# A change to a kernel

A Trainium2 kernel in Tile. Each change is traced through the code before it is run; then its result is given, and at the end why.

## The inputs

From the reference program:

~~~python
D_MODEL = 1024
BATCH = 1
SEQ = 512
DEPTH = 1
N_ATTN_HEADS = 8
HEAD_DIM = 64
D_ATTN = N_ATTN_HEADS * HEAD_DIM
MOBA_BLOCK = 256
MOBA_TOPK = 3
MOBA_QUERY_CHUNK = 32
SSM_GROUP = 16
D_SSM = D_MODEL - D_ATTN
N_SSM_GROUPS = D_SSM // SSM_GROUP
SSM_STATE = 64
DT_MIN = 1e-3
DT_MAX = 1e-1
D_MIX = D_ATTN + D_SSM
D_IN = 3 * D_ATTN + D_SSM
D_FF = 256 * ((8 * D_MODEL // 3 + 255) // 256)
RMS_EPS = 1e-6
NEG_INF = -1e30
kernel_name = 'hymba_moba_s5_macaron_layer'
_first_inputs = setup_inputs
_narrow_inputs = setup_inputs
~~~

The reference program's inputs, by name, type and shape:

~~~text
x: float32 [1, 512, 1024]
ffn1_pre_g: float32 [1, 1024]
ffn1_w_gate: float32 [1, 1024, 2816]
ffn1_w_up: float32 [1, 1024, 2816]
ffn1_w_down: float32 [1, 2816, 1024]
ffn1_post_g: float32 [1, 1024]
mix_pre_g: float32 [1, 1024]
w_in: float32 [1, 1024, 2048]
lam_re: float32 [1, 32, 64]
lam_im: float32 [1, 32, 64]
log_dt: float32 [1, 32]
b_re: float32 [1, 32, 64, 16]
b_im: float32 [1, 32, 64, 16]
c_re: float32 [1, 32, 16, 64]
c_im: float32 [1, 32, 16, 64]
d_skip: float32 [1, 32, 16]
w_glu: float32 [1, 512, 512]
b_glu: float32 [1, 512]
attn_out_g: float32 [1, 512]
ssm_out_g: float32 [1, 512]
w_out: float32 [1, 1024, 1024]
mix_post_g: float32 [1, 1024]
ffn2_pre_g: float32 [1, 1024]
ffn2_w_gate: float32 [1, 1024, 2816]
ffn2_w_up: float32 [1, 1024, 2816]
ffn2_w_down: float32 [1, 2816, 1024]
ffn2_post_g: float32 [1, 1024]
~~~

## The kernel

This version passes the check below. Parts that the changes do not touch are left out, as marked.

~~~python
import math
from contextlib import ExitStack
import numpy as np
import concourse.bass as bass
import concourse.tile as tile
from concourse import mybir
F32 = mybir.dt.float32
F32R = mybir.dt.float32r
AF = mybir.ActivationFunctionType
OP = mybir.AluOpType
AX = mybir.AxisListType
PSUM = bass.MemoryType.PSUM
P = 128
S = 512
D = 1024
F = 2816
NF = F // P
NK = D // P
EPS = 1e-6
H = 256
class Core:
    def __init__(self, tc, ctx):
        self.tc = tc
        self.nc = nc = tc.nc
        self.ctx = ctx
        self.const = ctx.enter_context(tc.tile_pool(name="const", bufs=1))
        self.ps = ctx.enter_context(tc.tile_pool(name="ps", bufs=8, space=PSUM))
        self.wk = ctx.enter_context(tc.tile_pool(name="wk", bufs=1))
        self.wp = ctx.enter_context(tc.tile_pool(name="wp", bufs=4))
        self.ident = self.const.tile([P, P], F32, name="ident")
        self.h = [self.const.tile([P, D], F32, name=f"h{t}") for t in range(4)]
        self.xh = self.const.tile([P, NK, S], F32R, name="xh")
        self.xl = self.const.tile([P, NK, S], F32R, name="xl")
        self.mhalf = self.const.tile([P, 1], F32, name="mhalf")
        nc.vector.memset(self.mhalf, -0.5)
        self.n = 0
    def bank(self, name):
        self.n += 1
        return self.ps.tile([P, 512], F32, tag="ps", name=f"{name}_{self.n}")
    def small(self, name, w=1):
        self.n += 1
        return self.wk.tile([P, w], F32, tag=f"sm{w}", bufs=16 if w == 1 else 8, name=f"{name}_{self.n}")
    def rsqrt(self, ss, add):
        v, rs = self.small("v"), self.small("rs")
        if ss.shape[1] == 2:
            self.nc.vector.scalar_tensor_tensor(v, ss[:, 0:1], add, ss[:, 1:2], op0=OP.add, op1=OP.add)
        else:
            self.nc.vector.tensor_reduce(v, ss, AX.X, OP.add)
            self.nc.vector.tensor_scalar(v, v, add, None, op0=OP.add)
        self.nc.gpsimd.tensor_tensor(rs, v, self.mhalf, OP.pow)
        return rs
    def t512(self, name):
        self.n += 1
        return self.wk.tile([P, 512], F32, tag="t512", bufs=6, name=f"{name}_{self.n}")
    def gain(self, row, scale=None):
        nc = self.nc
        self.n += 1
        g = self.wk.tile([P, D], F32, tag="g", bufs=2, name=f"g_{self.n}")
        self.tc.keep_in_program_order(nc.sync.dma_start(g, row.partition_broadcast(P)))
        if scale is not None:
            nc.vector.tensor_scalar(g, g, scale, None, op0=OP.mult)
        return g
    def load(self, src, w=1024):
        self.n += 1
        raw = self.wp.tile([P, 1024], F32, tag="w0", bufs=3, name=f"w0_{self.n}")[:, :w]
        self.nc.sync.dma_start(raw, src)
        return raw
    def weight(self, src, w=1024, raw=None, pool=None, eng=None):
        nc = self.nc
        if raw is None:
            raw = self.load(src, w)
        self.n += 1
        hi, lo = ((pool or self.wp).tile([P, 1024], F32R, tag=f"w{i}", name=f"w{i}_{self.n}")[:, :w] for i in (1, 2))
        nc.scalar.activation(hi, raw, AF.Copy)
        (eng or nc.vector).tensor_tensor(lo, raw, hi.bitcast(F32), OP.subtract)
        return hi, lo
    def pre_norm(self, t, g, on_dve=False):
        nc = self.nc
        ss = self.small("ss", 2)
        xn = [self.t512("xn") for _ in range(2)]
        with self.tc.high_priority(PRIO):
            for q in range(2):
                src = self.h[t][:, 512 * q:512 * q + 512]
                if on_dve:
                    nc.vector.tensor_tensor_reduce(xn[q], src, src, 1.0, 0.0, OP.mult, OP.add, ss[:, q:q + 1])
                else:
                    nc.scalar.activation(xn[q], src, AF.Square, accum_out=ss[:, q:q + 1])
            rs = self.rsqrt(ss, D * EPS)
            for q in range(2):
                c = slice(512 * q, 512 * q + 512)
                nc.vector.scalar_tensor_tensor(xn[q], self.h[t][:, c], rs, g[q] if isinstance(g, list) else g[:, c],
                                               op0=OP.mult, op1=OP.mult)
        def transposes():
            with self.tc.high_priority(PRIO):
                for q in range(2):
                    self.turn(t, q, xn[q])
        return transposes
    def turn(self, t, q, xn):
        nc = self.nc
        pt = self.bank("tp")
        for j in range(4):
            nc.tensor.transpose(pt[:, j * P:(j + 1) * P], xn[:, j * P:(j + 1) * P], self.ident)
        p3 = pt.rearrange("p (k c) -> p k c", k=4)
        hi, lo = (x[:, 4 * q:4 * q + 4, t * P:(t + 1) * P] for x in (self.xh, self.xl))
        nc.scalar.activation(hi, p3, AF.Copy)
        nc.vector.tensor_tensor(lo, p3, hi.bitcast(F32), OP.subtract)
    def mm3(self, out, ah, al, bh, bl, first, last):
        nc = self.nc
        nc.tensor.matmul(out, ah, bh, start=first, stop=False)
        nc.tensor.matmul(out, ah, bl, start=False, stop=False)
        nc.tensor.matmul(out, al, bh, start=False, stop=last)
    def proj_T(self, units, out, cols, ks=range(NK)):
        hi, lo = units
        c0, c1 = cols
        for k in ks:
            self.mm3(out[:, c0:c1], hi[:, k * P:(k + 1) * P], lo[:, k * P:(k + 1) * P],
                     self.xh[:, k, c0:c1], self.xl[:, k, c0:c1], k == 0, k == NK - 1)
    def halves(self, units, hooks):
        for half in range(2):
            for i, (u, pb) in enumerate(units):
                self.proj_T(u, pb, (half * H, half * H + H))
                if half == 0:
                    for f in hooks.get(i, ()):
                        f()
    def open_ffn(self, ctx, tab):
        def pool(name, c, bufs=1):
            self.n += 1
            return c.enter_context(self.tc.tile_pool(name=f"{name}_{self.n}", bufs=bufs, reuse_waits="tile"))
        self.hid = pool("hida", ctx)
        below, low, self.top = ExitStack(), ExitStack(), ExitStack()
        self.xsum = pool("xsum", below)
        self.filler = None
        if tab is not None:
            self.filler = tab.steps(pool("tab", self.top), self.nc.vector)
        def drain():
            for _ in self.filler or ():
                pass
            self.filler = None
            self.top.close()
            self.top = ExitStack()
        def first():
            drain()
            self.late = pool("hidb", low).tile([P, NF - HALF_F, S], F32, name=f"late_{self.n}")
            self.sum = pool("sum", self.top)
        def second():
            drain()
            p = pool("split", self.top, 3)
            if tab is not None:
                self.filler = tab.rest(pool("rest", self.top), self.xsum, self.nc.vector)
            return p
        def third():
            drain()
            low.close()
            below.close()
            return pool("last", self.top, LAST)
        self.open_first, self.open_second, self.open_third = first, second, third
    def ring(self, tag, n, dt):
        base = 3 if tag == "w0" else 4
        i = self.turns[tag] = self.turns.get(tag, -1) + 1
        self.n += 1
        own = i % (base + n) < base
        return (self.wp if own else self.sum).tile([P, 1024], dt, tag=tag, bufs=base if own else n, name=f"{tag}_{self.n}")
    def parts(self, src):
        nc = self.nc
        hi, lo = self.ring("w1", 1, F32R), self.ring("w2", 1, F32R)
        nc.scalar.activation(hi, src, AF.Copy)
        nc.vector.tensor_tensor(lo, src, hi.bitcast(F32), OP.subtract)
        return hi, lo
    def input_sums(self):
        nc = self.nc
        v = nc.vector
        self.n += 1
        tt = [self.xsum.tile([P, 2, 4, H], F32R, tag=f"t{i}", name=f"t{i}_{self.n}") for i in (1, 2, 4)]
        tt = [(t[:, 0], t[:, 1]) for t in tt]
        def at(x, a, b, r):
            return x[:, 4 * a + 2 * r:4 * a + 2 * r + 2, H * b:H * b + H]
        def whole(a, b, r):
            f = self.t512("b").rearrange("p (k c) -> p k c", k=2)
            v.tensor_tensor(f, at(self.xh, a, b, r).bitcast(F32), at(self.xl, a, b, r).bitcast(F32), OP.add)
            return f
        def sub(f, g, hi, lo):
            v.tensor_tensor(f, f, g, OP.subtract)
            nc.scalar.activation(hi, f, AF.Copy)
            v.tensor_tensor(lo, f, hi.bitcast(F32), OP.subtract)
        for r in range(2):
            t1, t2, t4 = ([x[:, 2 * r:2 * r + 2] for x in t] for t in tt)
            b11, b12 = whole(0, 0, r), whole(0, 1, r)
            sub(b12, b11, *t1)
            b22 = whole(1, 1, r)
            sub(b22, b12, *t2)
            b21 = whole(1, 0, r)
            sub(b21, b22, *t4)
        def third():
            for r in range(2):
                b22, b12 = whole(1, 1, r), whole(0, 1, r)
                sub(b22, b12, at(self.xh, 0, 1, r), at(self.xl, 0, 1, r))
        x = (self.xh, self.xl)
        return third, {1: (*x, 0, 0), 2: (*x, 4, 0), 3: (*x, 4, H), 7: (*x, 0, H),
                       5: (*tt[0], 0, 0), 6: (*tt[1], 0, 0), 4: (*tt[2], 0, 0)}
    def weight_sums(self, raws, spare):
        nc = self.nc
        v = nc.vector
        p, r = slice(0, 512), slice(512, 1024)
        w = [{} for _ in raws]
        for d, (ra, rb) in zip(w, raws):
            a = self.parts(ra)
            d[1], d[2] = (*a, 0), (*a, 4)
        for d, (ra, rb), s1 in zip(w, raws, spare):
            self.n += 1
            x = [self.sum.tile([P, 512], F32R, tag=f"s1{j}", bufs=2, name=f"s1{j}_{self.n}") for j in "hl"]
            v.tensor_tensor(s1, rb[:, p], rb[:, r], OP.add)
            nc.scalar.activation(x[0], s1, AF.Copy)
            v.tensor_tensor(x[1], s1, x[0].bitcast(F32), OP.subtract)
            d[5] = (*x, 0)
        for d, (ra, rb), s1 in zip(w, raws, spare):
            v.tensor_tensor(rb[:, p], ra[:, p], rb[:, p], OP.subtract)
            v.tensor_tensor(ra[:, p], s1, ra[:, p], OP.subtract)
            v.tensor_tensor(ra[:, r], ra[:, r], ra[:, p], OP.subtract)
            c = self.parts(ra)
            d[6], d[3] = (*c, 0), (*c, 4)
        for d, (ra, rb) in zip(w, raws):
            b = self.parts(rb)
            d[7], d[4] = (*b, 0), (*b, 4)
        return w
    def pairs(self, wgu, f0, hidden, sums, done):
        nc = self.nc
        v = nc.vector
        self.turns = {}
        lo, hi = slice(0, H), slice(H, 512)
        banks = [[self.bank(n) for n in ("c11", "c21", "c12", "p5")] for m in range(2)]
        for m in range(2):
            for i in (1, 2):
                nc.tensor.matmul(banks[m][i][:, lo], self.xh[:, 0, :P], self.xh[:, 0, lo], start=True, stop=True)
        third, x = sums
        for fa in range(f0, NF, 2):
# ... lines 236 to 243 left out
            def product(m, i, out, first, last):
                ah, al, ka = w[m][i]
                bh, bl, kb, c = x[i]
                for k in range(4):
                    s = slice((ka + k) * P, (ka + k + 1) * P)
                    t = slice(c, c + H)
                    for n, (l, r) in enumerate(((ah, bh), (ah, bl), (al, bh))):
                        nc.tensor.matmul(out, l[:, s], r[:, kb + k, t], start=first and k == 0 and n == 0,
                                         stop=last and k == 3 and n == 2, skip_group_check=True)
            p5, c22 = [None, None], [None, None]
            for i in (1, 5, 6, 2, 7, 3, 4):
                for m in range(2):
                    c11, c21, c12, tmp = (b[:, lo] for b in banks[m])
                    product(m, i, {1: c11, 2: c11, 5: tmp, 3: c12}.get(i, c21), i in (1, 5), i in (5, 2, 3, 4))
                    with self.tc.high_priority(PRIO):
                        if i == 1:
                            nc.scalar.activation(c21, c11, AF.Copy)
                        elif i == 5:
                            p5[m] = self.t512("p5")[:, lo]
                            nc.scalar.activation(p5[m], tmp, AF.Copy)
                        elif i == 6:
                            v.tensor_tensor(c12, c21, p5[m], OP.add)
                        elif i == 7:
                            c22[m] = self.t512("c22")[:, lo]
                            v.tensor_tensor(c22[m], c21, p5[m], OP.add)
                if i in (2, 7, 3, 4):
                    f, h = {2: (0, 0), 7: (1, 1), 3: (0, 1), 4: (1, 0)}[i]
                    src = c22 if i == 7 else [banks[m][{2: 0, 3: 2, 4: 1}[i]][:, lo] for m in range(2)]
                    done(fa + f, h, *src)
    def ffn(self, wgu, wd, gains, tail, hooks, first, direct, store=None):
        nc = self.nc
        hidden, gpost, pools, sums = [], [], [], []
        def evac(f, pg, pu):
            sg = self.t512("sg")
            h = self.hid.tile([P, S], F32, name=f"h{f}_{self.n}", tag=f"h{f}")
            nc.scalar.activation(sg, pg, AF.Silu)
            nc.vector.tensor_tensor(h, sg, pu, OP.mult)
            hidden.append(h)
            if f == 3:
                gpost.extend(gains())
            for _ in range(STEPS.get(f, 0)):
                next(self.filler or iter(()), None)
            if f == max(1, direct - 3):
                sums.append(self.input_sums())
            if f == direct - 2:
                self.open_first()
        NS = 2
        us = [(u, self.bank("gu")) for u in first]
        self.halves(us, hooks)
        for f in range(NS):
            evac(f, us[2 * f][1], us[2 * f + 1][1])
        for f in range(NS, direct):
            ug, uu = self.weight(wgu[f, 0]), self.weight(wgu[f, 1])
            pg, pu = self.bank("pg"), self.bank("pu")
            self.proj_T(ug, pg, (0, S))
            self.proj_T(uu, pu, (0, S))
            evac(f, pg, pu)
        hidden.extend(self.hid.tile([P, S], F32, name=f"h{f}_{self.n}", tag=f"h{f}") for f in range(direct, HALF_F))
        hidden.extend(self.late[:, f] for f in range(NF - HALF_F))
        def done(f, half, pg, pu):
            sg = self.t512("sg")[:, :H]
            c = slice(half * H, half * H + H)
            nc.scalar.activation(sg, pg, AF.Silu)
            nc.vector.tensor_tensor(hidden[f][:, c], sg, pu, OP.mult)
        self.pairs(wgu, direct, hidden, sums[0], done)
        pools.append(self.open_second())
        def split(k, pool, bufs):
            hi, lo = (pool.tile([P, S], F32R, tag=f"s{j}", bufs=bufs, name=f"s{j}_{self.n}") for j in "hl")
            nc.scalar.activation(hi, hidden[k], AF.Copy)
            nc.vector.tensor_tensor(lo, hidden[k], hi.bitcast(F32), OP.subtract)
            return hi, lo
        def mm(t, d, k, a, w):
            c = slice(d * 512, (d + 1) * 512)
            self.mm3(acc[t][d], a[0][:, t * P:(t + 1) * P], a[1][:, t * P:(t + 1) * P], w[0][:, c], w[1][:, c],
                     k == order[0], k == order[-1])
        order = [*range(HALF_F, NF), *range(HALF_F)]
        acc = [[self.bank("d") for d in range(2)] for t in range(4)]
        held = []
        for i, k in enumerate(order):
            if i == NF - HALF_F:
                pools.append(self.open_third())
            last = i >= NF - LAST
            a = split(k, pools[-1], 3 if len(pools) == 1 else LAST + 2)
# ... lines 327 to 353 left out
        left = []
# ... lines 355 to 363 left out
LAST = 5
DIRECT1 = 8
STEPS = {1: 1, 2: 1, 3: 2, 4: 2, 5: 4}
DIRECT2 = 4
PRIO = 400
HALF_F = 11
def lay_gate_up(wg, wu):
    def one(w):
        return w.reshape(NK, P, NF, P).transpose(2, 1, 0, 3).reshape(NF, P, NK * P)
    return np.ascontiguousarray(np.stack([one(wg), one(wu)], axis=1))
DRAM = bass.MemoryType.DRAM
E32 = float(np.float32(math.e))
EDEL = math.log(math.e) - math.log(E32)
MAGIC = 12582912.0
# ... lines 378 to 380 left out
PIF = 3.1415925
def cmul(eng, ore, oim, ar, ai, br, bi, t1, t2):
    eng.tensor_tensor(t1, ar, br, OP.mult)
    eng.tensor_tensor(t2, ai, bi, OP.mult)
    eng.tensor_tensor(ore, t1, t2, OP.subtract)
    eng.tensor_tensor(t1, ar, bi, OP.mult)
    eng.tensor_tensor(t2, ai, br, OP.mult)
    eng.tensor_tensor(oim, t1, t2, OP.add)
class Tables:
    def __init__(self, core, ctx, lam, bpad, bturn, cpad, dcol, i32):
        self.core, self.nc = core, core.nc
        self.lam, self.bpad, self.bturn, self.cpad, self.dcol, self.i32 = lam, bpad, bturn, cpad, dcol, i32
        dp = ctx.enter_context(core.tc.tile_pool(name="tabdram", bufs=1, space=DRAM))
        self.si = [dp.tile([4, P, 512], F32, name=f"si{j}") for j in range(2)]
        self.ca = [dp.tile([4, P, 512], F32, name=f"ca{j}") for j in range(2)]
        self.e = [dp.tile([4, P, 512], F32, name=f"e{j}") for j in range(2)]
        self.m = dp.tile([4, P, 224], F32, name="m")
        self.w = dp.tile([2, 4, 16 * P], F32, name="win")
        self.sm = core.const.tile([P, 16, 24], F32, name="ssm_small")
        self.ns = 0
    def s16(self):
        self.ns += 1
        return self.sm[:, :, self.ns - 1]
    def powe(self, x):
        nc = self.nc
        y, c = self.s16(), self.tmp
        nc.gpsimd.tensor_tensor(y, self.ebase, x, OP.pow)
        nc.vector.tensor_scalar(c, x, EDEL, 1.0, op0=OP.mult, op1=OP.add)
        nc.vector.tensor_tensor(y, y, c, OP.mult)
        return y
    def scalars(self, pool):
        nc = self.nc
        v = nc.vector
        self.tmp, self.ebase = self.s16(), self.s16()
        v.memset(self.ebase, E32)
        pk = pool.tile([P, 48], F32, name="lam")
        self.core.tc.keep_in_program_order(nc.sync.dma_start(pk, self.lam))
        lr, li, ldt = pk[:, 0:16], pk[:, 16:32], pk[:, 32:48]
        dt = self.powe(ldt)
# ... lines 420 to 426 left out
        v.tensor_scalar(n, ang, 1.0 / (2 * math.pi), MAGIC, op0=OP.mult, op1=OP.add)
        v.tensor_scalar(n, n, MAGIC, None, op0=OP.subtract)
        for c in (C1, C2, C3):
            v.scalar_tensor_tensor(ang, n, -c, ang, op0=OP.mult, op1=OP.add)
        v.tensor_scalar(ang, ang, PIF, -PIF, op0=OP.min, op1=OP.max)
        si, co = self.s16(), self.s16()
        nc.scalar.activation(si, ang, AF.Sin)
        nc.scalar.activation(co, ang, AF.Sin, scale=0.5)
# ... lines 435 to 455 left out
        t2 = self.s16()
        cmul(v, u2r, u2i, co, si, co, si, t, t2)
        cmul(v, self.u4r, self.u4i, u2r, u2i, u2r, u2i, t, t2)
    def steps(self, pool, vec):
        nc, core = self.nc, self.core
        self.scalars(pool)
        def bc(a, *n):
            a = a.unsqueeze(2) if len(n) == 1 else a
            return a.to_broadcast([P, 16, n[0]])
        win = pool.tile([P, 2, 4, 16], F32, name="win")
        wt = [pool.tile([P, 16], F32, name=f"wt{j}") for j in range(2)]
# ... lines 467 to 471 left out
        ab = [pool.tile([P, 16, 32], F32, name=f"ab{j}") for j in range(2)]
        t1, t2 = (pool.tile([P, 512], F32, name=f"tt{j}").rearrange("p (c x) -> p c x", c=16) for j in range(2))
        b0 = [pool.tile([P, 16, 32], F32, name=f"b0{j}") for j in range(2)]
        for j in range(2):
            core.tc.keep_in_program_order(nc.sync.dma_start(b0[j].rearrange("p c x -> p (c x)"), self.bpad[j]))
        cx = [pool.tile([P, 16, 5, 32], F32, name=f"cx{j}") for j in range(2)]
# ... lines 478 to 492 left out
        dc = pool.tile([P, 4], F32, name="dcol")
        core.tc.keep_in_program_order(nc.sync.dma_start(dc, self.dcol))
        i32 = pool.tile([P, 32], F32, name="i32")
        core.tc.keep_in_program_order(nc.sync.dma_start(i32, self.i32))
        pt = core.bank("si")
# ... lines 498 to 501 left out
        for q in range(4):
            mst = pool.tile([P, 224], F32, name=f"mst{q}")
# ... lines 504 to 517 left out
    def rest(self, pool, wide, vec):
        nc, core = self.nc, self.core
        tt = wide.tile([P, 2, 512], F32, tag="t4", name="ett")
        tt = [tt[:, j] for j in range(2)]
        et = [wide.tile([P, 16, P], F32, tag=f"t{j + 1}", name=f"e{j}") for j in range(2)]
# ... lines 523 to 537 left out
        for q in range(4):
            f, b = ([pool.tile([P, 512], F32, tag=f"{n}{j}", name=f"{n}{j}_{q}") for j in range(2)] for n in "fb")
# ... lines 540 to 544 left out
            t = [pool.tile([P, 512], F32, tag=f"st{j}", name=f"st{j}_{q}") for j in range(2)]
# ... lines 546 to 550 left out
PRIO_A = 5000
ORDER = """k0a X0 q0 X1 k0b v0 Y0 v1 S0 X2 v2 v3 S1 T0 Y1 k1a X3 k1b q1 P0 T1 q2a S2 Y2 S3 q2b P1 T2 k2 P2
T3 Y3 S4 S5 q3a q3b k3a k3b T4 P3 G0 S6 T5 S7 P4 G1 A0 T6 P5 G2 A1 P6 T7 G3 P7 A3 A2"""
def mixer(core, tab, wq, wv, ws, woa, woz, wg, cols, rmat, gpost, tail, hooks, ahead):
    nc, tc = core.nc, core.tc
    ctxl, ctxa, ctxb = ExitStack(), ExitStack(), ExitStack()
    DP = ctxl.enter_context(tc.tile_pool(name="mixd", bufs=1, space=DRAM))
    L = ctxl.enter_context(tc.tile_pool(name="mixl", bufs=1, reuse_waits="tile"))
    A = ctxa.enter_context(tc.tile_pool(name="mixa", bufs=1, reuse_waits="tile"))
    v = nc.vector
    cc = L.tile([P, 12], F32, name="cols")
    nc.sync.dma_start(cc, cols)
    ga, gz, bg = cc[:, 0:4], cc[:, 4:8], cc[:, 8:12]
    hb = L.tile([P, 4], F32, name="hb")
    v.tensor_scalar(hb, bg, 0.5, None, op0=OP.mult)
    rm = A.tile([P, 512], F32, name="rm")
    nc.sync.dma_start(rm, rmat)
    ones = L.tile([P, 1], F32, name="ones")
    v.memset(ones, 1.0)
    mh4 = L.tile([P, 4], F32, name="mh4")
    v.memset(mh4, -0.5)
    qs = L.tile([P, 4], F32, name="qs")
# ... lines 573 to 575 left out
    sd = DP.tile([4, P, 4, P], F32, name="sd")
    yd = DP.tile([4, P, 4, P], F32, name="yd")
    u4 = [A.tile([P, 4, P], F32, name=f"u4_{q}") for q in range(4)]
    quad = lambda name: core.t512(name).rearrange("p (c j) -> p c j", c=4)
    us = [(core.weight(ws[q]), core.bank("s")) for q in range(4)]
    core.halves(us, hooks)
    for q, (u, pb) in enumerate(us):
        sp = quad("sperm")
# ... lines 584 to 588 left out
    kl = [A.tile([P, S], F32R, name=f"kl{e}") for e in range(2)]
    for e in range(2):
        v.memset(kl[e][64 - 64 * e:128 - 64 * e].bitcast(F32), 0.0)
    def project(j, m, part):
        if part != "b":
            qk[j] = core.weight(wq[j, m]), core.bank("qk")
        u, pb = qk[j]
        core.proj_T(u, pb, (0, S), {"a": range(4), "b": range(4, 8)}.get(part, range(8)))
        if part == "a":
            return
        with tc.high_priority(PRIO_A):
            stack(j, m, pb)
    def stack(j, m, pb):
        for e in range(2):
            own, other = slice(64 * e, 64 * e + 64), slice(64 - 64 * e, 128 - 64 * e)
            t = qk[j, e] = A.tile([P, S], F32R, tag=f"qk{j}{e}", name=f"qk{j}{m}{e}")
            if j == 0:
                g = qs[own, m:m + 1]
                nc.scalar.activation(t[own], pb[own], AF.Copy, scale=g)
                v.scalar_tensor_tensor(t[other], pb[own], g, t[own].bitcast(F32), op0=OP.mult, op1=OP.subtract)
            else:
                nc.scalar.activation(t[own], pb[own], AF.Copy)
                nc.scalar.activation(t[other], pb[own], AF.Copy)
                v.tensor_tensor(kl[e][own], pb[own], t[own].bitcast(F32), OP.subtract)
    vn = [A.tile([P, 8, P], F32R, name=f"vn{t}") for t in range(4)]
# ... lines 614 to 617 left out
        hi, lo = core.weight(wv[u])
# ... lines 619 to 629 left out
    at = [L.tile([P, S], F32, name=f"at{m}") for m in range(4)]
    asum = L.tile([P, S], F32, name="asum")
# ... lines 632 to 634 left out
    def scores(hd):
# ... lines 636 to 638 left out
        sp = sps[hd] = A.tile([P, 1280], F32, tag="sp", bufs=2, name=f"sp{hd}")
# ... lines 640 to 655 left out
    def transposed(hd):
        sp = sps[hd]
        hi, lo = pts[hd] = [A.tile([P, 1280], F32R, tag=f"pt{j}", name=f"pt{j}{hd}") for j in range(2)]
# ... lines 659 to 686 left out
    yt = [L.tile([P, 4, P], F32, name=f"yt{q}") for q in range(4)]
    st = {}
    def state(q):
        def ld(src, tag):
            t = A.tile([P, 4, P], F32, tag=tag, bufs=2 if tag[:2] == "si" else 1, name=f"{tag}{q}")
            nc.sync.dma_start(t.rearrange("p a b -> p (a b)"), src)
            return t
# ... lines 694 to 701 left out
        t1, t2, t3, t4 = (quad("rt") for i in range(4))
# ... lines 703 to 709 left out
        hr, hi = (A.tile([P, 4, P], F32, tag=f"h{i}", name=f"h{i}_{q}") for i in range(2))
# ... lines 711 to 721 left out
        tm = A.tile([P, 4, P], F32, tag="tm", name=f"tm{q}")
# ... lines 723 to 726 left out
    def read(q):
        ca, tm, hr, hi = st[q]
        py = core.bank("y").rearrange("p (c j) -> p c j", c=4)
# ... lines 730 to 737 left out
        nc.scalar.activation(w, w, AF.Tanh, scale=math.sqrt(2 / math.pi))
        y4 = quad("y4")
        v.scalar_tensor_tensor(y4, w, 1.0, py, op0=OP.add, op1=OP.mult)
        nc.sync.dma_start(yd[q], y4)
        for c in range(4):
            nc.sync.dma_start(yt[q][32 * c:32 * c + 32], yd[q].rearrange("(t r) c j -> c r t j", t=4)[c])
    def split(src, gain, k):
        hi, lo = core.xh[:, k], core.xl[:, k]
        nc.scalar.activation(hi, src, AF.Copy, scale=gain)
        v.scalar_tensor_tensor(lo, src, gain, hi.bitcast(F32), op0=OP.mult, op1=OP.subtract)
    wgs, pu = [], []
    def glu(m):
        if m == 0:
            wgs.extend(core.weight(wg[i]) for i in range(2))
            for q in range(4):
                src = yt[q].rearrange("p t j -> p (t j)")
                nc.scalar.activation(core.xh[:, 4 + q], src, AF.Copy)
                v.tensor_tensor(core.xl[:, 4 + q], src, core.xh.bitcast(F32)[:, 4 + q], OP.subtract)
        pu.append(core.bank("u"))
        for q in range(4):
            whi, wlo = wgs[q // 2]
            c = (q % 2) * 512 + m * P
            core.mm3(pu[m], whi[:, c:c + P], wlo[:, c:c + P], core.xh[:, 4 + q], core.xl[:, 4 + q], q == 0, q == 3)
    order = ORDER
    ops = dict(v=project_v, X=state, Y=read, S=scores, T=transposed, P=weigh, G=glu,
               A=lambda m: split(at[m], ga[:, m:m + 1], m))
    for o in order.split():
        with tc.high_priority(PRIO_A) if o[0] in "STP" else ExitStack():
# ... lines 766 to 772 left out
    def token_scale(sums, mul, add):
        pb = core.bank("ss")
        for t in range(4):
            nc.tensor.matmul(pb[:, t:t + 1], sums[:, t * P:(t + 1) * P], ones, start=True, stop=True)
        vv, rs = core.small("vv", 4), core.small("rs4", 4)
        v.tensor_scalar(vv, pb[:, :4], mul, add, op0=OP.mult, op1=OP.add)
        nc.gpsimd.tensor_tensor(rs, vv, mh4, OP.pow)
        return rs
    ctxa.close()
    B = ctxb.enter_context(tc.tile_pool(name="mixb", bufs=1, reuse_waits="tile"))
    zsum = B.tile([P, S], F32, name="zsum")
    for m in range(4):
        th = B.tile([P, 4, P], F32, tag="th", bufs=2, name=f"th{m}")
        nc.scalar.activation(th.rearrange("p t j -> p (t j)"), pu[m], AF.Tanh, bias=hb[:, m:m + 1], scale=0.25)
        zn = B.tile([P, S], F32, tag="zn", bufs=2, name=f"zn{m}")
# ... lines 788 to 795 left out
    mt = [B.tile([P, D], F32, name=f"mt{t}") for t in range(4)]
    zp = ctxb.enter_context(tc.tile_pool(name="wz", bufs=4, reuse_waits="tile"))
# ... lines 798 to 800 left out
        pb = [core.bank("wo") for d in range(2)]
# ... lines 802 to 816 left out
    def finish(t):
        with tc.high_priority(PRIO):
            ss = core.small("ssm", 2)
            for d in range(2):
                nc.scalar.activation(core.t512("junk"), mt[t][:, d * 512:(d + 1) * 512], AF.Square, accum_out=ss[:, d:d + 1])
            rs = core.rsqrt(ss, D * EPS)
            for d in range(2):
                c = slice(d * 512, (d + 1) * 512)
                v.tensor_tensor(mt[t][:, c], mt[t][:, c], gpost[:, c], OP.mult)
                v.scalar_tensor_tensor(core.h[t][:, c], mt[t][:, c], rs, core.h[t][:, c], op0=OP.mult, op1=OP.add)
        return tail(t)
# ... lines 828 to 832 left out
    left = [finish(0)]
    half_out(1, 1)
    left.append(finish(1))
    half_out(2, 1)
    left[0]()
    left.append(finish(2))
    half_out(3, 0)
    left[1]()
    ahead()
    half_out(3, 1)
    left.append(finish(3))
    ctxb.close()
    ctxl.close()
    return left[2:]
def lay_cols(w):
    k, m = w.shape
    return np.ascontiguousarray(w.reshape(k // P, P, m // P, P).transpose(2, 1, 0, 3).reshape(m // P, P, k))
def lay_rows(w, n):
    k, m = w.shape
    return np.ascontiguousarray(w.reshape(k // (P * n), n, P, m).transpose(0, 2, 1, 3).reshape(k // (P * n), P, n * m))
def lay_pair(x):
    return x.reshape(16, 2, 64).transpose(1, 2, 0).reshape(P, 16)
def lay_pad(x):
    y = np.zeros((2, 64, 16, 2, 16), x.dtype)
    z = x.reshape(16, 2, 64, 16)
    for g in range(2):
        y[g, :, :, g] = z[:, g].transpose(1, 0, 2)
    return y.reshape(P, 512)
def _lay(i):
    a = {k: np.asarray(v)[0] for k, v in i.items()}
    win, wo = a["w_in"], a["w_out"]
    out = dict(x=a["x"], ident=np.eye(P, dtype=np.float32))
    for f in (1, 2):
        n = f"ffn{f}_"
        out[f"wgu{f}"] = lay_gate_up(a[n + "w_gate"], a[n + "w_up"])
        out[f"wd{f}"] = a[n + "w_down"].reshape(NF, P, D)
    out["gains"] = np.stack([a[n] for n in ("ffn1_pre_g", "ffn1_post_g", "mix_pre_g", "mix_post_g", "ffn2_pre_g", "ffn2_post_g")])
    rel = np.arange(512)[None, :] - 384 - np.arange(P)[:, None]
    out["rmat"] = np.where(rel <= 0, rel, -1e30).astype(np.float32)
    out["i32"] = np.tile(np.eye(32, dtype=np.float32), (4, 1))
    out["lam"] = np.concatenate([lay_pair(a["lam_re"]), lay_pair(a["lam_im"]),
                                 lay_pair(np.repeat(a["log_dt"][:, None], 64, 1))], 1)
    out["bpad"] = np.stack([lay_pad(a["b_re"]), lay_pad(a["b_im"])])
    turn = out["bpad"].reshape(2, P, 16, 32).transpose(0, 3, 2, 1).reshape(2, 32, 16 * P)
    out["bturn"] = np.tile(turn, (1, 4, 1))
    out["cpad"] = np.stack([lay_pad(a["c_re"].transpose(0, 2, 1)), lay_pad(a["c_im"].transpose(0, 2, 1))])
    out["dcol"] = a["d_skip"].reshape(4, P).T
    out["cols"] = np.concatenate([a[n].reshape(4, P).T for n in ("attn_out_g", "ssm_out_g", "b_glu")], 1)
    out["wq"] = np.stack([lay_cols(win[:, :512]), lay_cols(win[:, 512:1024])])
    out["wv"] = lay_rows(win[:, 1024:1536], 2)
    out["ws"] = lay_cols(win[:, 1536:])
    for j, n in enumerate(("woa", "woz")):
        out[n] = np.stack([lay_rows(wo[512 * j:512 * j + 512, d * 512:d * 512 + 512], 2) for d in range(2)])
    out["wg"] = lay_rows(a["w_glu"], 2)
    return {k: np.ascontiguousarray(v) for k, v in out.items()}
WARM = (19, 3, 8, 3)
def layer(tc, ctx, a, out):
    nc = tc.nc
    c = Core(tc, ctx)
    sctx = ExitStack()
    sp = sctx.enter_context(tc.tile_pool(name="start", bufs=1))
    one = nc.const_aps.tensor(1.0, [P, 256], mybir.dt.bfloat16)
    row = sp.tile([1, D], F32, name="g0row")
    r32 = sp.tile([1, P], F32, name="r32")
    nc.vector.memset(r32, 32.0)
    gains = a["gains"]
    nc.sync.dma_start(c.h[0], a["x"][:P])
    nc.sync.dma_start(row, gains[0:1])
    nc.sync.dma_start(c.h[1], a["x"][P:2 * P])
    nc.sync.dma_start(c.ident, a["ident"])
    raws = [c.load(a["wgu1"][0, j]) for j in range(2)]
    for t in range(2, 4):
        nc.sync.dma_start(c.h[t], a["x"][t * P:(t + 1) * P])
    raws += [c.load(a["wgu1"][1, j]) for j in range(2)]
    tab = Tables(c, ctx, a["lam"], a["bpad"], a["bturn"], a["cpad"], a["dcol"], a["i32"])
    warm = c.bank("warm")
    def warm_up(n):
        for _ in range(n):
            nc.tensor.matmul(warm[:, :256], one[:, :P], one, start=True, stop=True)
    g = [c.bank("g0") for _ in range(2)]
    with tc.manual_schedule(engines={mybir.EngineType.DVE, mybir.EngineType.Activation}):
        warm_up(WARM[0])
        for q in range(2):
            nc.tensor.matmul(g[q], r32, row[:, 512 * q:512 * q + 512], start=True, stop=True)
        warm_up(WARM[1])
        ss, xn = [c.small("ss", 2) for t in range(2)], [[c.t512("xn") for q in range(2)] for t in range(2)]
        w0 = [c.wp.tile([P, 1024], F32R, tag=f"w{i}", name=f"first{i}") for i in (1, 2)]
        col = lambda q: slice(512 * q, 512 * q + 512)
        def square(t, q):
            src = c.h[t][:, col(q)]
            if t == 0 and q == 1:
                nc.vector.tensor_tensor_reduce(xn[t][q], src, src, 1.0, 0.0, OP.mult, OP.add, ss[t][:, q:q + 1])
            else:
                nc.scalar.activation(xn[t][q], src, AF.Square, accum_out=ss[t][:, q:q + 1])
        def scaled(t, q):
            nc.vector.scalar_tensor_tensor(xn[t][q], c.h[t][:, col(q)], rs[t], g[q], op0=OP.mult, op1=OP.mult)
        def split0(q):
            nc.scalar.activation(w0[0][:, col(q)], raws[0][:, col(q)], AF.Copy)
            nc.gpsimd.tensor_tensor(w0[1][:, col(q)], raws[0][:, col(q)], w0[0][:, col(q)].bitcast(F32), OP.subtract)
        square(0, 0)
        square(0, 1)
        rs = [c.rsqrt(ss[0], D * EPS)]
        square(1, 0)
        square(1, 1)
        scaled(0, 0)
        scaled(0, 1)
        rs.append(c.rsqrt(ss[1], D * EPS))
        c.turn(0, 0, xn[0][0])
        warm_up(WARM[3])
        split0(0)
        scaled(1, 0)
        scaled(1, 1)
        c.turn(0, 1, xn[0][1])
        split0(1)
        warm_up(WARM[2])
        c.turn(1, 0, xn[1][0])
        c.turn(1, 1, xn[1][1])
        first = [w0, c.weight(None, raw=raws[1])]
        left = [c.pre_norm(2, g)]
        first.append(c.weight(None, raw=raws[2]))
        left.append(c.pre_norm(3, g, on_dve=True))
        first.append(c.weight(None, raw=raws[3]))
    sctx.close()
    gn = []
    def load_gains():
        gn.append(c.gain(gains[2], 32.0))
        return [c.gain(gains[1])]
    with ExitStack() as s:
        c.open_ffn(s, tab)
        left = c.ffn(a["wgu1"], a["wd1"], load_gains, lambda t: c.pre_norm(t, gn[0]), {1: left[:1], 2: left[1:]},
                     first, DIRECT1)
    gp, gn = c.gain(gains[3], 32.0), c.gain(gains[4], 32.0)
    first = []
    left = mixer(c, tab, *(a[n] for n in ("wq", "wv", "ws", "woa", "woz", "wg", "cols", "rmat")), gp,
                 lambda t: c.pre_norm(t, gn), {0: left[:1], 2: left[1:]},
                 lambda: first.extend(c.weight(a["wgu2"][f, j]) for f in range(2) for j in range(2)))
    with ExitStack() as s:
        c.open_ffn(s, None)
        c.ffn(a["wgu2"], a["wd2"], lambda: [c.gain(gains[5])], None, {0: left[:1], 2: left[1:]}, first, DIRECT2, out)
def kernel(**inputs):
    import concourse.bacc as _bacc
    from concourse.bass_utils import run_bass_kernel_spmd as _run
    arrays = _lay(inputs)
    nc = _bacc.Bacc("TRN2", target_bir_lowering=False, num_devices=1, dynamic_dma_scratch_size=1024)
    aps = {n: nc.dram_tensor("in_" + n, x.shape, mybir.dt.from_np(x.dtype), kind="ExternalInput").ap()
           for n, x in arrays.items()}
    out = nc.dram_tensor("out_h", (S, D), F32, kind="ExternalOutput").ap()
    with tile.TileContext(nc, schedule_with_timeline_sim=True) as tc, tc.manual_schedule(engines={mybir.EngineType.PE, mybir.EngineType.Pool}), ExitStack() as ctx:
        layer(tc, ctx, aps, out)
    r = _run(nc, [{"in_" + n: x for n, x in arrays.items()}], core_ids=[0])
    return r.results[0]["out_h"].reshape(1, S, D)
~~~

## The check

Each version is built for the chip and then run in the instruction-level simulator with its race detector on. The run must end, and the outputs must be finite and agree with the reference within bounds. A version can fail by a data race, a semaphore race, a deadlock, NaN or inf, wrong values, a read of memory that it has not written, or a refusal by the build. The simulator fills memory that was never written with NaN and refuses most reads of bytes that still belong to an earlier tile. Tile gives a tile its slot at its first write; tiles of one tag take their slots in the order in which the code first writes them, while other ready work may be reordered; a deadlock over slots is found when the kernel is built. The race detector takes semaphore waits and drains, with what follows from them, as order. Queue order serves between TensorE's matmuls and transposes, except in the row-tile case below; on another engine it does not order a compute instruction's write after an earlier compute instruction's read, whatever the distance. It also counts as data races, when nothing orders them, two engines on one PSUM bank and 32-partition quadrant, reads included; two matmuls from different row tiles of one tiling mode into one bank and quadrant; and two Pool instructions in which different Q7 cores both read or both write the same 16 partitions, the cores being counted from each operand's start partition. A wait on an engine's compute instruction covers its earlier compute instructions. Most reads of SBUF or PSUM bytes last written under another tensor's name are refused, padding included.

## Change 1, to the kernel above

~~~diff
--- before.py
+++ after.py
@@ -34,12 +34,13 @@
         self.mhalf = self.const.tile([P, 1], F32, name="mhalf")
         nc.vector.memset(self.mhalf, -0.5)
         self.n = 0
+        self.xf = None
     def bank(self, name):
         self.n += 1
         return self.ps.tile([P, 512], F32, tag="ps", name=f"{name}_{self.n}")
     def small(self, name, w=1):
         self.n += 1
-        return self.wk.tile([P, w], F32, tag=f"sm{w}", bufs=16 if w == 1 else 8, name=f"{name}_{self.n}")
+        return self.wk.tile([P, w], F32, tag=f"sm{w}", bufs=12 if w == 1 else 8, name=f"{name}_{self.n}")
     def rsqrt(self, ss, add):
         v, rs = self.small("v"), self.small("rs")
         if ss.shape[1] == 2:
@@ -104,6 +105,65 @@
         hi, lo = (x[:, 4 * q:4 * q + 4, t * P:(t + 1) * P] for x in (self.xh, self.xl))
         nc.scalar.activation(hi, p3, AF.Copy)
         nc.vector.tensor_tensor(lo, p3, hi.bitcast(F32), OP.subtract)
+    def open_x(self, ctx, gcol):
+        pool = ctx.enter_context(self.tc.tile_pool(name="xf", bufs=1, reuse_waits="tile"))
+        self.xf = [pool.tile([P, NK, H], F32, name=f"xf{j}") for j in range(2)]
+        self.gcol = gcol
+    def turn_x(self, t, q, rows):
+        nc = self.nc
+        pt = self.bank("tp")
+        for j in range(4):
+            nc.tensor.transpose(pt[:, j * P:(j + 1) * P], rows[:, j * P:(j + 1) * P], self.ident)
+        k = slice(4 * q, 4 * q + 4)
+        f = self.xf[t // 2][:, k, t % 2 * P:t % 2 * P + P]
+        nc.vector.tensor_tensor(f, pt.rearrange("p (k c) -> p k c", k=4),
+                                self.gcol[:, k].unsqueeze(2).to_broadcast([P, 4, P]), OP.mult)
+        nc.scalar.activation(self.xh[:, k, t * P:(t + 1) * P], f, AF.Copy)
+    def low_x(self, t, q):
+        k = slice(4 * q, 4 * q + 4)
+        c = slice(t * P, (t + 1) * P)
+        f = self.xf[t // 2][:, k, t % 2 * P:t % 2 * P + P]
+        self.nc.vector.tensor_tensor(self.xl[:, k, c], f, self.xh[:, k, c].bitcast(F32), OP.subtract)
+    def norm_x(self, t, on_dve=False):
+        nc = self.nc
+        ss = self.small("ss", 2)
+        xn = [self.t512("xn") for _ in range(2)]
+        with self.tc.high_priority(PRIO):
+            for q in range(2):
+                self.square(t, q, xn[q], ss, on_dve)
+            rs = self.rsqrt(ss, D * EPS)
+            for q in range(2):
+                nc.scalar.activation(xn[q], self.h[t][:, 512 * q:512 * q + 512], AF.Copy, scale=rs)
+        def transposes():
+            with self.tc.high_priority(PRIO):
+                for q in range(2):
+                    self.turn_x(t, q, xn[q])
+                    self.low_x(t, q)
+        return transposes
+    def square(self, t, q, junk, ss, on_dve):
+        src = self.h[t][:, 512 * q:512 * q + 512]
+        if on_dve:
+            self.nc.vector.tensor_tensor_reduce(junk, src, src, 1.0, 0.0, OP.mult, OP.add, ss[:, q:q + 1])
+        else:
+            self.nc.scalar.activation(junk, src, AF.Square, accum_out=ss[:, q:q + 1])
+    def late_norm(self, banks):
+        nc = self.nc
+        v = nc.vector
+        diag = self.t512("diag")
+        for t in range(2):
+            v.tensor_scalar(diag[:, t * P:(t + 1) * P], self.ident, self.rs[t], None, op0=OP.mult)
+        pb = banks[-1][:, H:]
+        nc.tensor.matmul(pb, nc.const_aps.tensor(1.0, [P, P], F32), diag[:, :H], start=True, stop=True)
+        rsb = self.t512("rsb")[:, :H]
+        nc.scalar.activation(rsb, pb, AF.Copy)
+        for b in banks:
+            v.tensor_tensor(b[:, :H], b[:, :H], rsb, OP.mult)
+        for q in range(2):
+            k = slice(4 * q, 4 * q + 4)
+            f = self.xf[0][:, k]
+            v.tensor_tensor(f, f, rsb.unsqueeze(1).to_broadcast([P, 4, H]), OP.mult)
+            nc.scalar.activation(self.xh[:, k, :H], f, AF.Copy)
+            v.tensor_tensor(self.xl[:, k, :H], f, self.xh[:, k, :H].bitcast(F32), OP.subtract)
     def mm3(self, out, ah, al, bh, bl, first, last):
         nc = self.nc
         nc.tensor.matmul(out, ah, bh, start=first, stop=False)
@@ -115,13 +175,22 @@
         for k in ks:
             self.mm3(out[:, c0:c1], hi[:, k * P:(k + 1) * P], lo[:, k * P:(k + 1) * P],
                      self.xh[:, k, c0:c1], self.xl[:, k, c0:c1], k == 0, k == NK - 1)
-    def halves(self, units, hooks):
+    def halves(self, units, hooks, by_part=False):
         for half in range(2):
             for i, (u, pb) in enumerate(units):
-                self.proj_T(u, pb, (half * H, half * H + H))
+                if half == 0 and i == 0 and by_part:
+                    pairs = ((u[0], self.xh), (u[0], self.xl), (u[1], self.xh))
+                    for n, (a, b) in enumerate(pairs):
+                        for k in range(NK):
+                            self.nc.tensor.matmul(pb[:, :H], a[:, k * P:(k + 1) * P], b[:, k, :H],
+                                                  start=n == 0 and k == 0, stop=n == 2 and k == NK - 1)
+                else:
+                    self.proj_T(u, pb, (half * H, half * H + H))
                 if half == 0:
                     for f in hooks.get(i, ()):
                         f()
+            if half == 0 and by_part:
+                self.late_norm([pb for u, pb in units])
     def open_ffn(self, ctx, tab):
         def pool(name, c, bufs=1):
             self.n += 1
@@ -172,6 +241,23 @@
         self.n += 1
         tt = [self.xsum.tile([P, 2, 4, H], F32R, tag=f"t{i}", name=f"t{i}_{self.n}") for i in (1, 2, 4)]
         tt = [(t[:, 0], t[:, 1]) for t in tt]
+        x = (self.xh, self.xl)
+        moving = {1: (*x, 0, 0), 2: (*x, 4, 0), 3: (*x, 4, H), 7: (*x, 0, H),
+                  5: (*tt[0], 0, 0), 6: (*tt[1], 0, 0), 4: (*tt[2], 0, 0)}
+        if self.xf is not None:
+            (b11, b21), (b12, b22) = ((f[:, 0:4], f[:, 4:8]) for f in self.xf)
+            self.xf = None
+            def parts(f, hi, lo):
+                nc.scalar.activation(hi, f, AF.Copy)
+                v.tensor_tensor(lo, f, hi.bitcast(F32), OP.subtract)
+            v.tensor_tensor(b22, b22, b12, OP.subtract)
+            v.tensor_tensor(b12, b12, b11, OP.subtract)
+            parts(b12, *tt[0])
+            v.tensor_tensor(b11, b22, b11, OP.add)
+            parts(b11, *tt[1])
+            v.tensor_tensor(b21, b21, b11, OP.subtract)
+            parts(b21, *tt[2])
+            return lambda: parts(b22, x[0][:, 0:4, H:], x[1][:, 0:4, H:]), moving
         def at(x, a, b, r):
             return x[:, 4 * a + 2 * r:4 * a + 2 * r + 2, H * b:H * b + H]
         def whole(a, b, r):
@@ -194,9 +280,7 @@
             for r in range(2):
                 b22, b12 = whole(1, 1, r), whole(0, 1, r)
                 sub(b22, b12, at(self.xh, 0, 1, r), at(self.xl, 0, 1, r))
-        x = (self.xh, self.xl)
-        return third, {1: (*x, 0, 0), 2: (*x, 4, 0), 3: (*x, 4, H), 7: (*x, 0, H),
-                       5: (*tt[0], 0, 0), 6: (*tt[1], 0, 0), 4: (*tt[2], 0, 0)}
+        return third, moving
     def weight_sums(self, raws, spare):
         nc = self.nc
         v = nc.vector
@@ -283,13 +367,13 @@
                 gpost.extend(gains())
             for _ in range(STEPS.get(f, 0)):
                 next(self.filler or iter(()), None)
-            if f == max(1, direct - 3):
+            if f == max(1, direct - (4 if self.xf is not None else 3)):
                 sums.append(self.input_sums())
             if f == direct - 2:
                 self.open_first()
         NS = 2
         us = [(u, self.bank("gu")) for u in first]
-        self.halves(us, hooks)
+        self.halves(us, hooks, self.xf is not None)
         for f in range(NS):
             evac(f, us[2 * f][1], us[2 * f + 1][1])
         for f in range(NS, direct):
@@ -396,7 +480,7 @@
         self.e = [dp.tile([4, P, 512], F32, name=f"e{j}") for j in range(2)]
         self.m = dp.tile([4, P, 224], F32, name="m")
         self.w = dp.tile([2, 4, 16 * P], F32, name="win")
-        self.sm = core.const.tile([P, 16, 24], F32, name="ssm_small")
+        self.sm = core.const.tile([P, 16, 22], F32, name="ssm_small")
         self.ns = 0
     def s16(self):
         self.ns += 1
@@ -867,6 +951,7 @@
         out[f"wgu{f}"] = lay_gate_up(a[n + "w_gate"], a[n + "w_up"])
         out[f"wd{f}"] = a[n + "w_down"].reshape(NF, P, D)
     out["gains"] = np.stack([a[n] for n in ("ffn1_pre_g", "ffn1_post_g", "mix_pre_g", "mix_post_g", "ffn2_pre_g", "ffn2_post_g")])
+    out["g0col"] = a["ffn1_pre_g"].reshape(NK, P).T
     rel = np.arange(512)[None, :] - 384 - np.arange(P)[:, None]
     out["rmat"] = np.where(rel <= 0, rel, -1e30).astype(np.float32)
     out["i32"] = np.tile(np.eye(32, dtype=np.float32), (4, 1))
@@ -885,74 +970,55 @@
         out[n] = np.stack([lay_rows(wo[512 * j:512 * j + 512, d * 512:d * 512 + 512], 2) for d in range(2)])
     out["wg"] = lay_rows(a["w_glu"], 2)
     return {k: np.ascontiguousarray(v) for k, v in out.items()}
-WARM = (19, 3, 8, 3)
+WARM = (19, 3, 6)
 def layer(tc, ctx, a, out):
     nc = tc.nc
     c = Core(tc, ctx)
-    sctx = ExitStack()
-    sp = sctx.enter_context(tc.tile_pool(name="start", bufs=1))
+    sx = ExitStack()
     one = nc.const_aps.tensor(1.0, [P, 256], mybir.dt.bfloat16)
-    row = sp.tile([1, D], F32, name="g0row")
-    r32 = sp.tile([1, P], F32, name="r32")
-    nc.vector.memset(r32, 32.0)
     gains = a["gains"]
     nc.sync.dma_start(c.h[0], a["x"][:P])
-    nc.sync.dma_start(row, gains[0:1])
+    nc.sync.dma_start(c.ident, a["ident"])
+    gcol = c.const.tile([P, NK], F32, name="gcol")
+    nc.sync.dma_start(gcol, a["g0col"])
     nc.sync.dma_start(c.h[1], a["x"][P:2 * P])
-    nc.sync.dma_start(c.ident, a["ident"])
     raws = [c.load(a["wgu1"][0, j]) for j in range(2)]
     for t in range(2, 4):
         nc.sync.dma_start(c.h[t], a["x"][t * P:(t + 1) * P])
     raws += [c.load(a["wgu1"][1, j]) for j in range(2)]
     tab = Tables(c, ctx, a["lam"], a["bpad"], a["bturn"], a["cpad"], a["dcol"], a["i32"])
     warm = c.bank("warm")
+    c.open_x(sx, gcol)
     def warm_up(n):
         for _ in range(n):
             nc.tensor.matmul(warm[:, :256], one[:, :P], one, start=True, stop=True)
-    g = [c.bank("g0") for _ in range(2)]
     with tc.manual_schedule(engines={mybir.EngineType.DVE, mybir.EngineType.Activation}):
         warm_up(WARM[0])
-        for q in range(2):
-            nc.tensor.matmul(g[q], r32, row[:, 512 * q:512 * q + 512], start=True, stop=True)
-        warm_up(WARM[1])
-        ss, xn = [c.small("ss", 2) for t in range(2)], [[c.t512("xn") for q in range(2)] for t in range(2)]
+        nc.vector.tensor_scalar(gcol, gcol, 32.0, None, op0=OP.mult)
+        for t in range(2):
+            for q in range(2):
+                c.turn_x(t, q, c.h[t][:, 512 * q:512 * q + 512])
+            warm_up(WARM[1 + t])
         w0 = [c.wp.tile([P, 1024], F32R, tag=f"w{i}", name=f"first{i}") for i in (1, 2)]
         col = lambda q: slice(512 * q, 512 * q + 512)
-        def square(t, q):
-            src = c.h[t][:, col(q)]
-            if t == 0 and q == 1:
-                nc.vector.tensor_tensor_reduce(xn[t][q], src, src, 1.0, 0.0, OP.mult, OP.add, ss[t][:, q:q + 1])
-            else:
-                nc.scalar.activation(xn[t][q], src, AF.Square, accum_out=ss[t][:, q:q + 1])
-        def scaled(t, q):
-            nc.vector.scalar_tensor_tensor(xn[t][q], c.h[t][:, col(q)], rs[t], g[q], op0=OP.mult, op1=OP.mult)
-        def split0(q):
+        for q in range(2):
             nc.scalar.activation(w0[0][:, col(q)], raws[0][:, col(q)], AF.Copy)
-            nc.gpsimd.tensor_tensor(w0[1][:, col(q)], raws[0][:, col(q)], w0[0][:, col(q)].bitcast(F32), OP.subtract)
-        square(0, 0)
-        square(0, 1)
-        rs = [c.rsqrt(ss[0], D * EPS)]
-        square(1, 0)
-        square(1, 1)
-        scaled(0, 0)
-        scaled(0, 1)
-        rs.append(c.rsqrt(ss[1], D * EPS))
-        c.turn(0, 0, xn[0][0])
-        warm_up(WARM[3])
-        split0(0)
-        scaled(1, 0)
-        scaled(1, 1)
-        c.turn(0, 1, xn[0][1])
-        split0(1)
-        warm_up(WARM[2])
-        c.turn(1, 0, xn[1][0])
-        c.turn(1, 1, xn[1][1])
+        for q in range(2):
+            for t in range(2):
+                c.low_x(t, q)
+        for q in range(2):
+            nc.vector.tensor_tensor(w0[1][:, col(q)], raws[0][:, col(q)], w0[0][:, col(q)].bitcast(F32), OP.subtract)
         first = [w0, c.weight(None, raw=raws[1])]
-        left = [c.pre_norm(2, g)]
+        left = [c.norm_x(2)]
         first.append(c.weight(None, raw=raws[2]))
-        left.append(c.pre_norm(3, g, on_dve=True))
+        left.append(c.norm_x(3, on_dve=True))
         first.append(c.weight(None, raw=raws[3]))
-    sctx.close()
+        c.rs = []
+        for t in range(2):
+            ss = c.small("ss", 2)
+            for q in range(2):
+                c.square(t, q, warm, ss, False)
+            c.rs.append(c.rsqrt(ss, D * EPS))
     gn = []
     def load_gains():
         gn.append(c.gain(gains[2], 32.0))
@@ -961,6 +1027,7 @@
         c.open_ffn(s, tab)
         left = c.ffn(a["wgu1"], a["wd1"], load_gains, lambda t: c.pre_norm(t, gn[0]), {1: left[:1], 2: left[1:]},
                      first, DIRECT1)
+    sx.close()
     gp, gn = c.gain(gains[3], 32.0), c.gain(gains[4], 32.0)
     first = []
     left = mixer(c, tab, *(a[n] for n in ("wq", "wv", "ws", "woa", "woz", "wg", "cols", "rmat")), gp,
~~~

### Trace

1. Hunks in the diff's order.
- `Core.__init__`: `self.xf = None`. `small`: tag `sm1` goes from 16 to 12 slots.
- New `open_x`, `turn_x`, `low_x`, `norm_x`, `square`, `late_norm`: pool `xf` with two tiles [128, 8, 256] F32, banks of tag `ps`, tag `t512`, `xh`, `xl`, `gcol`.
- `halves`: `by_part` order for the first unit, then `late_norm`.
- `input_sums`: new branch on `self.xf`, which also sets `self.xf = None`; writes `xsum` tags `t1`, `t2`, `t4`.
- `evac`: the index that triggers `input_sums` depends on `self.xf`. `ffn` passes `self.xf is not None` to `halves`.
- `ssm_small`: 24 to 22 columns. `_lay`: `g0col`. `WARM` has three entries.
- `layer`: pool `start`, its row and the g0 banks are gone; `gcol`, transposes of raw `h`, low parts, late squares into `warm`, `c.rs`; `sx.close()` after the first ffn.

2. Start-up. `gcol` [128, 8] is written by DMA and multiplied by 32 before `turn_x` reads it. `turn_x(0..1)` transposes `c.h[t]` after its DMA, with `ident` loaded. The DVE product has one PSUM input and one SBUF input, which is legal. ACT writes `xh` from `f`; `low_x` then writes `xl`. All bytes are written under their own names before they are read.

3. Are `c.rs` and `warm` safe? `c.square(t, q, warm, ss, False)` has ACT write 512 fp32 to PSUM, a 4-byte dtype and one bank. `warm` was last written by TensorE, and Tile orders that pair. `rsqrt` yields (sum + D·EPS)^-0.5, and the 32 sits in `gcol`. Start-up asks for 8 `sm1` tiles of 12. Closed.

4. `late_norm`: ones transposed times `diag` gives `rs` of each token on every partition. It writes columns 256 to 511 of the fourth unit's bank with start=True. By the Trainium skill's PSUM page that clears the bank's bits, not data; the group in columns 0 to 255 has already ended. Half 1 then starts its own group there. Scaling `b[:, :H]` is linear in x, so the late factor is exact in meaning. The `t512` use is 2 + 2 `xn` tiles, `diag` and `rsb`, six of six, and the `xn` tiles are freed by the hooks at i=1 and i=2, before `late_norm`. Closed.

5. Space, bytes per partition. Const: 512 + 3·16384 + 32 + 1408 + 32 = 51136. `wk`: 384 + 256 + 256 + 12288 + 8192 = 21376. `wp`: 11·4096 = 45056. `xf`: 16384. `hida`: 11·2048 = 22528. `xsum`: 3·8192 = 24576. Sum 181056. `hidb` adds 22528, giving 203584. In `second`, split takes 12288 and the printed tags of `rest` 8192 + 4096, so 228160 against 229376 − 1024 = 228352. In `first`, `w1`, `w2` and `s1` take 16384; the `w0` ring count is in left-out lines of `pairs`. What is printed fits; the rest cannot be totalled.

6. `input_sums`, new branch. xf[0] gives b11, b21 and xf[1] gives b12, b22. b22−b12, then b12−b11 to `t1`; b11 = (b22−b12)+b11 to `t2`. The old code has `t2` = b22 − (b12−b11), which is the same value. b21 − that goes to `t4`. The third value is b22−b12, as in the old `third`. The algebra closes.

7. How often is it called? The line is `if f == max(1, direct - (4 if self.xf is not None else 3))`, with `DIRECT1 = 8`, and is evaluated afresh in each `evac`.
- f = 0..3: `xf` is set, target 4, no call.
- f = 4: `xf` is set, target 4, call. The branch runs `self.xf = None`. `sums` has one entry.
- f = 5: `xf` is None, target max(1, 5) = 5. The condition holds again. Second call, old path.
- f = 6: target 5, no call; `open_first` runs. f = 7: none.
So `sums` has two entries, and `self.pairs(wgu, direct, hidden, sums[0], done)` uses the first.

8. What does the second call touch? It asks `self.xsum` for new tiles of tags `t1`, `t2`, `t4`. The pool is opened with bufs=1. The first call's tiles are read by `product(m, 5 / 6 / 4, ...)` in `pairs` through `sums[0]`, later in the code and up to the last `fa`. A tile is released only after all its accessors, so the second `t1`, `t2`, `t4` cannot get their slots until those matmuls are done.

9. Can the matmuls in `pairs` run while the second call waits? In the second call each `whole` takes one `t512` tile, and `sub` works in place on it, then ACT copies it to `hi`. For r = 0: b11 and b12 are written, b12−b11 is held for `t1`; b22 is held for `t2`; b21 is held for `t4`. Only b11 becomes free. r = 1 holds three more. That is six tiles held, and `t512` has `bufs=6`. The next `t512` in code order is `sg` of `evac(6)`. It gets no slot, as first writes of a tag go in code order.

10. The circle: `sg` of f = 6 and the later `p5` tiles of `pairs` wait for a `t512` slot. Those slots wait for `sub` to write the second `t1`, `t2`, `t4`. These wait for the products of `pairs` over the first tiles. In `pairs`, i = 6 reads `p5[m]` into c12, and i = 3 accumulates there after it, so the matmul chain needs `p5`. No reordering of ready work opens this, because slot order in `t512` is fixed.

11. The second ffn has `xf` None throughout with direct = 4: target 1 only, one call. `mixer` is not affected by this condition.

12. Forecast: start-up, late scaling and algebra hold. The one certain fault is the re-evaluated condition at f = 5, which calls `input_sums` twice against single-slot tags whose first tiles are still to be read. The slot cycle is met when the kernel is scheduled, before any value is computed, so a deadlock found by the build is expected.

Verdict before the run: it deadlocks (chance of passing: 3 in 100).

### Result

The version deadlocked.

~~~text
DeadlockException: Deadlock detected!
Tile t1_81_962 (needed by I-970, InstActivation from kernel.py::269) is waiting for a slot of tag 't1' of pool 'xsum_30' (bufs=1); all of that tag's slots are held by t1_67_810.
Tile t2_81_963 (needed by I-975, InstActivation from kernel.py::269) is waiting for a slot of tag 't2' of pool 'xsum_30' (bufs=1); all of that tag's slots are held by t2_67_811.
Tile t4_81_964 (needed by I-980, InstActivation from kernel.py::269) is waiting for a slot of tag 't4' of pool 'xsum_30' (bufs=1); all of that tag's slots are held by t4_67_812.
Tile w0_166_1636 (needed by I-1637, InstDMACopy from kernel.py::324) is waiting for a slot of tag 'w0' of pool 'sum_98' (bufs=2); all of that tag's slots are held by w0_117_1160, w0_140_1396.
Tile sg_96_1061 (needed by I-1063, InstActivation from kernel.py::363) is waiting for a slot of tag 't512' of pool 'wk' (bufs=6); all of that tag's slots are held by b_83_967, b_84_972, b_85_977, b_87_984, b_88_989, b_89_994.
Tile c11_106_1142 (needed by I-1204, InstMatmult from kernel.py::335) is waiting for a slot of tag 'ps' of pool 'ps' (bufs=8); all of that tag's slots are held by c12_108_1144, c12_112_1148, c21_107_1143, c21_111_1147, pg_103_1085, pg_94_1011, pu_104_1086, pu_95_1012.
Tile w1_130_1198 (needed by I-1200, InstActivation from kernel.py::235) is waiting for a slot of tag 'w1' of pool 'wp' (bufs=4); all of that tag's slots are held by w1_118_1162, w1_120_1166, w1_124_1183, w1_126_1190.
Tile g_411_3906 (needed by I-3907, InstDMACopy from kernel.py::60) is waiting for a slot of tag 'g' of pool 'wk' (bufs=2); all of that tag's slots are held by g_58_715, g_59_718.
Tile w0_168_1640 (needed by I-1641, InstDMACopy from kernel.py::324) is waiting for a slot of tag 'w0' of pool 'wp' (bufs=3); all of that tag's slots are held by w0_141_1398, w0_142_1400, w0_143_1402.
[cut]
~~~

## Trying a fix

Steps 7 to 10 found it. `t1_81_962`, `t2_81_963` and `t4_81_964` are the second call's tiles, `t1_67_810`, `t2_67_811` and `t4_67_812` the first's. `b_83_967` to `b_89_994` are the six held `t512` tiles that stop `sg_96_1061`. A repair must call `input_sums` once per `ffn`; `sums` already records that.

~~~diff
--- before.py
+++ after.py
@@ -368,5 +368,5 @@
             for _ in range(STEPS.get(f, 0)):
                 next(self.filler or iter(()), None)
-            if f == max(1, direct - (4 if self.xf is not None else 3)):
+            if not sums and f == max(1, direct - (4 if self.xf is not None else 3)):
                 sums.append(self.input_sums())
             if f == direct - 2:
~~~

At f = 4 `sums` is empty and the call fills it; at f = 5 the guard stops the second call. The second ffn still calls once, at f = 1, with its own fresh list. No tile is added. With the message's two `w0` slots, the `sum` pool takes 24576 bytes, so the stage reaches 228160 of 228352. Left-out lines, the cut part of the message and values or races never yet run remain the risk. Chance of passing: 85 in 100.

The patched version passed the check.

The pass confirms that one `input_sums` call per ffn removes the deadlock, and that the stages fit and the values agree; the patched version was not run on a chip. The patch cures the fault for the check. It drops a duplicate call whose entry in `sums` nothing read, so no overlap and no part of the change is given up. Another place to mend is `ffn`, where the target could be fixed once before `evac` runs.

## Why change 1 failed

The rule that decides the case is that a slot is freed only after all accesses to its tile, while tiles of one tag are first written in code order. It is Tile's rule for slots, and the build's message bears it out. Before the change the trigger was `max(1, direct - 3)`, which no call could move, so it fired once per ffn and the single-slot tags of `xsum` were asked for once before `pairs`.

On a chip. The build stops while the instructions are being ordered, so no program exists and nothing reaches a chip.

The trace in hindsight. The forecast was right, by the right cause. Step 7 decided it by running f = 4 and f = 5 with the condition evaluated afresh; steps 8 and 9 gave the held tags and the count of six. The message's list lacks numbers 82 and 86, the b11 of r = 0 and of r = 1, which fits their release. Step 10 named `sg` of f = 6 and the later `p5` tiles. `sg_96_1061` is in the message; the link from it to the matmuls that the message shows is a bank, earlier in the code than `p5`: `c11_106_1142` waits while `pg_94_1011` and `pu_95_1012` of f = 6 are still held. Step 5 rested partly on left-out lines; the pass of the patched version settles space.

To carry over. When a condition tested on every loop trip reads a flag that the guarded call itself clears, run the trips after the first hit: a second call may ask for new tiles of bufs=1 tags whose first tiles are still to be read.
